# A change to a kernel

A Trainium2 kernel in Tile. Each change is traced through the code before it is run; then its result is given, and at the end why.

## The inputs

From the reference program:

~~~python
D_MODEL = 2048
BATCH = 1
SEQ = 512
DEPTH = 1
CHUNK = 64
MIX_WIDTH = D_MODEL
POOL_WIDTH = MIX_WIDTH // 2
POOL_WINDOWS = (2, 4, 8, 16)
POOL_GROUP = POOL_WIDTH // len(POOL_WINDOWS)
HGRN_WIDTH = MIX_WIDTH - POOL_WIDTH
HGRN_HEAD_DIM = 128
HGRN_HEADS = HGRN_WIDTH // HGRN_HEAD_DIM
IN_WIDTH = POOL_WIDTH + 4 * HGRN_WIDTH
D_FF = 4 * D_MODEL
EPS = 1e-6
kernel_name = "hybrid_pool_hgrn2_sandwich_block"
_drawn_inputs = setup_inputs
def setup_inputs(seed: int = 0) -> dict:
    key = jax.random.key(seed)
    ks = jax.random.split(key, 16)
    f32 = jnp.float32
    nrm = lambda k, s, sc: jax.random.normal(k, s, f32) * sc
    gain = lambda k, s: 1.0 + 0.05 * jax.random.normal(k, s, f32)
    return {
        "x": jax.random.normal(ks[0], (BATCH, SEQ, D_MODEL), f32),
        "w_in": nrm(ks[1], (DEPTH, D_MODEL, IN_WIDTH), D_MODEL ** -0.5),
        "pool_w": nrm(ks[2], (DEPTH, len(POOL_WINDOWS), POOL_GROUP, POOL_GROUP), POOL_GROUP ** -0.5),
        "pool_b": nrm(ks[3], (DEPTH, len(POOL_WINDOWS), POOL_GROUP), 0.02),
        "pool_scale": gain(ks[4], (DEPTH, POOL_WIDTH)),
        "lb_logits": nrm(ks[5], (DEPTH + 1, HGRN_WIDTH), 0.5),
        "hgrn_norm_w": gain(ks[6], (DEPTH, HGRN_WIDTH)),
        "w_out": nrm(ks[7], (DEPTH, MIX_WIDTH, D_MODEL), MIX_WIDTH ** -0.5),
        "norm_mix_pre": gain(ks[8], (DEPTH, D_MODEL)),
        "norm_mix_post": gain(ks[9], (DEPTH, D_MODEL)),
        "norm_mlp_pre": gain(ks[10], (DEPTH, D_MODEL)),
        "norm_mlp_post": gain(ks[11], (DEPTH, D_MODEL)),
        "w_mlp_in": nrm(ks[12], (DEPTH, D_MODEL, D_FF), D_MODEL ** -0.5),
        "w_mlp_out": nrm(ks[13], (DEPTH, D_FF, D_MODEL), D_FF ** -0.5),
    }
def setup_inputs(seed=0):
    import zlib
    import numpy as np
    out = dict(_drawn_inputs(seed))
    spreads = {}
    factors = {'pool_b': 5.34}
    for name, (base, spread) in spreads.items():
        noise = np.random.default_rng([zlib.crc32(name.encode()), seed]).standard_normal(out[name].shape)
        drawn = base * np.exp(spread * noise) if base else spread * noise
        out[name] = __import__('jax').numpy.asarray(drawn.astype(out[name].dtype))
    for name, factor in factors.items():
        out[name] = (out[name] * factor).astype(out[name].dtype)
    return out
~~~

## The kernel

This version passes the check below. Parts that the changes do not touch are left out, as marked.

~~~python
from contextlib import ExitStack
import concourse.bass as bass
import concourse.tile as tile
from concourse import mybir
from concourse.masks import make_identity
from concourse._compat import with_exitstack
F32 = mybir.dt.float32
F32R = mybir.dt.float32r
U32 = mybir.dt.uint32
AF = mybir.ActivationFunctionType
ALU = mybir.AluOpType
AX = mybir.AxisListType
PSUM = bass.MemoryType.PSUM
P = 128
T = 512
NT = T // P
D = 2048
DFF = 8192
HW = 1024
EPS = 1e-6
PAD = 16
LEVELS = (1, 2, 4, 8, 16, 32, 64)
# ... lines 23 to 43 left out
):
# ... lines 45 to 48 left out
    const = ctx.enter_context(tc.tile_pool(name="const", bufs=1))
    small = ctx.enter_context(tc.tile_pool(name="small", bufs=2))
    pairs = ctx.enter_context(tc.tile_pool(name="pairs", bufs=6))
    wraw = ctx.enter_context(tc.tile_pool(name="wraw", bufs=2))
    wspl = ctx.enter_context(tc.tile_pool(name="wspl", bufs=2))
    dram = ctx.enter_context(tc.tile_pool(name="dram", bufs=1, space=bass.MemoryType.DRAM))
    psg_pool = tc.tile_pool(name="psg", bufs=4, space=PSUM)
    psg = psg_pool.__enter__()
    pss_pool = tc.tile_pool(name="pss", bufs=4, space=PSUM)
    pss = pss_pool.__enter__()
    hg = tc.tile_pool(name="hg", bufs=1)
    hgp = hg.__enter__()
    late = {}
    def junk_tile(shape, name, kind=F32):
        if "tp2" in late:
            return late["tp2"].tile(shape, kind, tag="junk", bufs=1, name=name)
        return hgp.tile(shape, kind, tag="junk", bufs=2, name=name)
    x2_dram = dram.tile([T, D], F32, name="x2_dram")
    h1_dram = dram.tile([DFF // 512, 2, P, 4, 256], F32, name="h1_dram")
    mix_dram = dram.tile([2, 2, 2, P, 4, 256], F32, name="mix_dram")
    sum_dram = {(n2, i, e): dram.tile([P, 4, 512], F32, name=f"ws{n2}{i}{e}")
                for n2 in range(2) for e in range(2) for i in (5, 6, 4, 7)}
    ident = const.tile([P, P], F32, name="ident")
    make_identity(nc, ident)
    ones = const.tile([P, P], F32, name="ones")
    nc.gpsimd.memset(ones, 1.0)
    ones_r = hgp.tile([P, P], F32R, name="ones_r")
    nc.vector.tensor_copy(ones_r, ones)
    masks = {}
    for m in LEVELS[:-2]:
        nb = 64 // m
        mk = hgp.tile([P, nb, m], F32, tag="mask_all", name=f"mask{m}")
        nc.gpsimd.memset(mk, 1.0)
        nc.gpsimd.affine_select(out=mk, in_=mk, compare_op=ALU.is_ge, fill=0.0,
                                base=0, pattern=[[-2 * m, nb], [0, m]], channel_multiplier=1)
        nc.gpsimd.affine_select(out=mk, in_=mk, compare_op=ALU.is_ge, fill=0.0,
                                base=m - 1, pattern=[[2 * m, nb], [0, m]], channel_multiplier=-1)
        masks[m] = hgp.tile([P, 16 // m, m], F32, name=f"qmask{m}")
        for r in range(0, P, 32):
            nc.gpsimd.tensor_copy(masks[m][r:r + 32], mk[r:r + 32, r // (2 * m):(r + 32) // (2 * m)])
    near_id = hgp.tile([P, 32], F32, name="near_id")
    for r in range(0, P, 32):
        nc.gpsimd.tensor_copy(near_id[r:r + 32], ident[r:r + 32, r:r + 32])
    edge = {}
    for w in (2, 4, 8, 16):
        e = hgp.tile([P, w], F32, name=f"edge{w}")
        for c in range(w):
            nc.gpsimd.memset(e[:, c:c + 1], float(w) / float(c + 1))
        edge[w] = e
    voff = {"npre": 0, "mpre": 16, "hnw": 32, "pscale": 40, "lb0": 48, "lb1": 56, "pb": 64}
    vec = const.tile([P, 72], F32, name="vec")
    nc.sync.dma_start(vec, vecs)
    neg_hnw = const.tile([P, 8], F32, name="neg_hnw")
    nc.gpsimd.tensor_scalar(out=neg_hnw, in0=vec[:, 32:40], scalar1=-1.0, scalar2=None, op0=ALU.mult)
    eps_t = const.tile([P, 1], F32, name="eps_t")
    nc.vector.memset(eps_t, 4.0 * EPS)
    warm = const.tile([P, 1], F32, name="warm")
    nc.scalar.activation(out=warm, in_=ones[:, 0:1], func=AF.Sqrt)
    def vcol(nm, i):
        return vec[:, voff[nm] + i:voff[nm] + i + 1]
    def vcols(nm, n):
        return vec[:, voff[nm]:voff[nm] + n]
    def rsqrt_tiny(dst, m_ap, n):
        s = small.tile([P, n], F32, name="rs_s")
        nc.scalar.activation(out=s, in_=m_ap, func=AF.Sqrt)
        nc.vector.reciprocal(out=dst, in_=s)
        t = small.tile([P, n], F32, name="rs_t")
        nc.vector.tensor_tensor(out=t, in0=dst, in1=dst, op=ALU.mult)
        nc.vector.tensor_tensor(out=t, in0=t, in1=m_ap, op=ALU.mult)
        nc.vector.tensor_scalar(out=t, in0=t, scalar1=-0.5, scalar2=1.5, op0=ALU.mult, op1=ALU.add)
        nc.vector.tensor_tensor(out=dst, in0=dst, in1=t, op=ALU.mult)
    def mean_eps(dst, ss, n):
        nc.vector.tensor_scalar(out=dst, in0=ss, scalar1=1.0 / n, scalar2=EPS, op0=ALU.mult, op1=ALU.add)
    def row_bcast(dst, col):
# ... lines 123 to 126 left out
        else:
            parts, left = [small.tile([P, NT], F32R, name=f"rb_c{k}") for k in range(2)], ones_r
# ... lines 129 to 135 left out
        ps = pss.tile([P, T], F32, tag="s", name="rb_ps")
        for k, dg in enumerate(dgs):
            nc.tensor.matmul(ps, left, dg.rearrange("p a b -> p (a b)"), start=k == 0, stop=k == len(dgs) - 1)
        nc.scalar.copy(out=dst, in_=ps)
    class Clock:
        def __init__(self):
            self.tasks = []
        def add(self, gen, wait=0):
            self.tasks.append([wait, gen])
        def tick(self):
            for tk in list(self.tasks):
                if tk[0] > 0:
                    tk[0] -= 1
                if tk[0] == 0:
                    try:
                        tk[0] = next(tk[1])
                    except StopIteration:
                        self.tasks.remove(tk)
        def drain(self):
            while self.tasks:
                self.tick()
# ... lines 157 to 161 left out
    def w_dma(pieces=1):
        g = w_dma_gen(pieces)
        if pieces > 1:
            return g
        next(g, None)
    def w_dma_gen(pieces):
        i = wnext["dma"]
        if i >= len(wlist):
            if behind["dma"]:
                behind["dma"].pop(0)()
            return
        wnext["dma"] += 1
        ap, br, bc = wlist[i]
        raw = wraw.tile([P, 4, 512], F32, tag="raw", name=f"wr{i}")
        src = ap[br, bc]
        wtiles[i] = raw
        n = 4 // pieces
        for k in range(0, 4, n):
            nc.sync.dma_start(raw[:, k:k + n, :], src[:, k:k + n, :])
            yield
    def plain_block(n2, a, b, e):
        return w_out[2 + e if a == 1 else e, 2 * n2 + b - 1]
    def flat_block(t):
        return t.rearrange("p a b -> p (a b)")
    def sum_steps(n2):
        for i, src, plus in ((5, (1, 1), (1, 2)), (6, 5, (2, 2)), (4, 6, (2, 1)), (7, (2, 2), (1, 2))):
            for e in range(2):
                s_ = sum_dram[n2, src, e] if type(src) is int else plain_block(n2, *src, e)
                yield nc.sync.dma_start(flat_block(sum_dram[n2, i, e]), flat_block(s_), max_dma_last_dim=2048)
            for e in range(2):
                yield nc.gpsimd.dma_start(flat_block(sum_dram[n2, i, e]), flat_block(plain_block(n2, *plus, e)),
                                          accum_op=ALU.add, max_dma_last_dim=2048)
    def all_sums():
        for n2 in range(2):
            yield from sum_steps(n2)
    weight_sums = all_sums()
    def w_split_gen(pieces):
        i = wnext["split"]
        if i >= len(wlist):
            if behind["split"]:
                yield from behind["split"].pop(0)()
            return
        wnext["split"] += 1
        raw = wtiles[i]
        hi = wspl.tile([P, 4, 512], F32R, tag="hi", name=f"wh{i}")
        lo = wspl.tile([P, 4, 512], F32R, tag="lo", name=f"wl{i}")
# ... lines 208 to 216 left out
    def w_split(pieces=2):
        for _ in w_split_gen(pieces):
            pass
    def new_pair(nm):
        t = pairs.tile([P, 2, 4, 512], F32R, tag="pp", name=nm)
        return t[:, 0], t[:, 1]
    unit_no = [0]
    def take_unit():
        i = unit_no[0]
        unit_no[0] += 1
        while wnext["split"] <= i:
            w_split()
            w_dma()
        return wtiles.pop(i)
    def first_block(banks, act, w, kt):
        (ah, al), (wh, wl) = act, w
        for oi, (l, r) in enumerate(((wh, ah), (wh, al), (wl, ah))):
            for j in range(4):
                nc.tensor.matmul(banks[j], l[:, kt, j * P:(j + 1) * P], r[:, kt, :], start=oi == 0, stop=False)
# ... lines 236 to 248 left out
    def new_banks(name):
        return [psg.tile([P, 512], F32, tag="g", name=f"{name}_{j}") for j in range(4)]
# ... lines 251 to 339 left out
    NC = DFF // 512
    xT = [new_pair(f"xT{u}") for u in range(4)]
    ss_x = const.tile([P, NT, 2], F32, name="ss_x")
    rstd1 = const.tile([P, NT], F32, name="rstd1")
    rbc = const.tile([P, T], F32, name="rbc")
    xts = []
    for u in range(4):
        xt = hgp.tile([P, NT, 512], F32, tag=("Q", "K", "V", "ST")[u], name=f"xt{u}")
# ... lines 348 to 357 left out
    for k in range(2):
        xr = pairs.tile([P, 2, D], F32, tag="pp", name=f"xrow{k}")
        for t in range(2):
            x_rows.append(xr[:, t])
    def load_rows(*ts):
        for t in ts:
            nc.sync.dma_start(x_rows[t], x2d[t * P:(t + 1) * P, :])
    def keep_warm(n):
        ps = pss.tile([P, P], F32, tag="s", name="warm_ps")
        for _ in range(n):
            nc.tensor.matmul(ps, ident, ones, start=True, stop=True)
    keep_warm(10)
    def feed_x(u, kt):
        ph, pl = xT[u]
        src = xts[u][:, kt, :]
        gain = vcol("npre", u * 4 + kt)
        if (u, kt) == (0, 0):
            nc.vector.tensor_scalar(out=ph[:, kt, :], in0=src, scalar1=gain, scalar2=None, op0=ALU.mult)
        else:
            nc.scalar.activation(out=ph[:, kt, :], in_=src, func=AF.Copy, scale=gain)
        nc.vector.scalar_tensor_tensor(out=pl[:, kt, :], in0=src, scalar=gain, in1=ph[:, kt, :].bitcast(F32),
                                       op0=ALU.mult, op1=ALU.subtract)
    def norm1():
        for t in range(4):
            for h in range(2):
                half = x_rows[t][:, h * 1024:(h + 1) * 1024]
                nc.scalar.activation(out=half, in_=half, func=AF.Square, accum_out=ss_x[:, t, h:h + 1])
        ssr = small.tile([P, NT], F32, name="ssr")
        nc.vector.tensor_reduce(out=ssr, in_=ss_x, axis=AX.X, op=ALU.add)
        mean_eps(ssr, ssr, D)
        rsqrt_tiny(rstd1, ssr, NT)
        return row_bcast(rbc, rstd1)
    lbv = hgp.tile([P, 8], F32, name="lbv")
    nomlb = hgp.tile([P, 8], F32, name="nomlb")
    omlb = hgp.tile([P, 8], F32, name="omlb")
    def lower_bound_task():
        mx = small.tile([P, 8], F32, name="lb_mx")
        e0 = small.tile([P, 8], F32, name="lb_e0")
        e1 = small.tile([P, 8], F32, name="lb_e1")
# ... lines 397 to 407 left out
    MX = {}
    def mixed_room(nm):
        MX[nm] = pairs.tile([P, 2, 8, 256], F32R, tag="pp", name=f"mx{nm}")
    def mixed(i, e):
        nm, h = {(1, 0): ("12a", 0), (2, 0): ("12a", 1), (4, 0): ("4", 0), (4, 1): ("4", 1),
                 (1, 1): ("12b", 0), (2, 1): ("12b", 1)}[i, e]
        return MX[nm][:, :, 4 * h:4 * h + 4]
    def stash(c, q, k, src, scales, room=None):
        sg = (junk_tile([P, 512], "signed") if room is None else room).rearrange("p (t s) -> p t s", t=2)
        for t in range(2):
            nc.scalar.activation(out=sg[:, t], in_=src[:, t * 256:(t + 1) * 256], func=AF.Copy,
                                 scale=scales[(t + 1 + q) % 2])
        nc.scalar.dma_start(mix_dram[c, q].rearrange("t p k s -> p t k s")[:, :, k, :], sg)
    def pool_chunk(c, tags):
        st = {}
        UW = PAD + T
        def evac(j, bank):
            if j == 0:
                st["U"] = hgp.tile([P, 4, UW], F32, tag=tags[0], name=f"pu{c}")
                nc.gpsimd.memset(st["U"][:, :, 0:PAD], 0.0)
                st["pw"] = hgp.tile([P, 2, 2, 256], F32, tag="ST", name=f"pw{c}")
                nc.sync.dma_start(st["pw"], pool_w[0, 2 * c:2 * c + 2].rearrange("g (ct p) o -> p g ct o", p=P))
            if c:
                nc.vector.tensor_tensor(out=st["U"][:, j, PAD:], in0=bank, in1=rbc, op=ALU.mult)
            else:
                nc.scalar.copy(out=st["U"][:, j, PAD:], in_=bank)
        def task():
            U = st["U"]
# ... lines 436 to 439 left out
            A = hgp.tile([P, 4, UW], F32, tag=tags[1], name=f"pa{c}")
            B = hgp.tile([P, 4, UW], F32, tag=tags[2], name=f"pb{c}")
            def add(dst, src, sh, lo, sl):
                nc.vector.tensor_tensor(out=dst[:, sl, lo:], in0=src[:, sl, lo:], in1=src[:, sl, lo - sh:UW - sh],
                                        op=ALU.add)
            def diff(g, w, s):
                sl = slice(2 * g, 2 * g + 2)
                nc.vector.tensor_tensor(out=s[:, sl, PAD:PAD + w], in0=s[:, sl, PAD:PAD + w],
                                        in1=edge[w].unsqueeze(1).to_broadcast([P, 2, w]), op=ALU.mult)
                nc.vector.scalar_tensor_tensor(out=s[:, sl, PAD:], in0=s[:, sl, PAD:], scalar=1.0 / w,
                                               in1=U[:, sl, PAD:], op0=ALU.mult, op1=ALU.subtract)
            lo2, hi2 = slice(0, 2), slice(2, 4)
            pw = hgp.tile([P, 2, 2, 2, 256], F32R, tag="K", name=f"ps{c}")
# ... lines 453 to 457 left out
            def split(g, sl, s):
                nc.scalar.copy(out=dh, in_=s[:, sl, PAD:])
                nc.vector.tensor_tensor(out=dl, in0=s[:, sl, PAD:], in1=dh.bitcast(F32), op=ALU.subtract)
            def maps(g):
                for o in range(2):
                    ps = pss.tile([P, 512], F32, tag="s", name="pps")
                    for ct in range(2):
                        wh, wl = (pw[:, k, g, ct, o * P:(o + 1) * P] for k in range(2))
                        nc.tensor.matmul(ps, wh, dh[:, ct], start=ct == 0, stop=False)
                        nc.tensor.matmul(ps, wh, dl[:, ct], start=False, stop=False)
                        nc.tensor.matmul(ps, wl, dh[:, ct], start=False, stop=ct == 1)
                    j = 2 * g + o
                    y = U[:, j, PAD:]
                    nc.vector.tensor_scalar(out=y, in0=ps, scalar1=vcol("pb", 4 * c + j),
                                            scalar2=vcol("pscale", 4 * c + j), op0=ALU.add, op1=ALU.mult)
                    if c == 0:
# ... lines 474 to 508 left out
    class Hgrn:
        def __init__(self, c):
            self.c = c
        def evac_f(self, j, bank):
            if j == 0:
                self.F = hgp.tile([P, 4, T], F32, tag="F", name=f"F{self.c}")
            nc.vector.tensor_tensor(out=self.F[:, j, :], in0=bank, in1=rbc, op=ALU.mult)
        def gates(self):
            self.K = hgp.tile([P, 4, T], F32, tag="K", name=f"K{self.c}")
# ... lines 518 to 528 left out
        def evac_q(self, j, bank):
            if j == 0:
                self.Q = hgp.tile([P, 4, T], F32, tag="Q", name=f"Q{self.c}")
            nc.vector.tensor_tensor(out=self.Q[:, j, :], in0=bank, in1=rbc, op=ALU.mult)
            if j == 0:
                clock.add(chain(self.scores, self.states), 2)
        def evac_v(self, t, bank):
            if t == 0:
                self.V = hgp.tile([P, NT, 512], F32, tag="V", name=f"V{self.c}")
            nc.scalar.activation(out=self.V[:, t, :], in_=bank, func=AF.Copy, scale=rstd1[:, t:t + 1])
        def evac_g(self, t, bank):
            if t == 0:
                self.G = hgp.tile([P, NT, 512], F32, tag="K", name=f"G{self.c}")
            nc.scalar.activation(out=self.G[:, t, :], in_=bank, func=AF.Sigmoid, scale=rstd1[:, t:t + 1])
        def scores(self):
            F, Q, K = self.F, self.Q, self.K
            self.ST = hgp.tile([P, 4, NT, P], F32, tag="ST", name=f"ST{self.c}")
            self.near = hgp.tile([P, 4, NT, 32], F32, tag="near", name=f"near{self.c}")
            pr = hgp.tile([P, 4, T], F32, tag="V", name=f"pr{self.c}")
            def near_sums(pr, n):
                ps = pss.tile([P, 4, NT, n], F32, tag="s", name="cps")
                for h in range(4):
                    src = pr[:, h].rearrange("p (w r x) -> p r w x", w=NT, r=4)
                    for r in range(4):
                        rs = slice(32 * r, 32 * r + 32)
                        nc.tensor.matmul(ps[rs, h], ones[:, 0:32], src[:, r], start=True, stop=True)
                return ps.rearrange("p h w x -> p (h w) x")
            for hp in range(2):
                hs = slice(2 * hp, 2 * hp + 2)
# ... lines 558 to 567 left out
            self.merge_near(1, next1.unsqueeze(3))
            nc.gpsimd.memset(self.ST, 0.0)
            self.decay(1, slice(0, 4))
            yield 2
# ... lines 572 to 576 left out
        def level(self, m):
            Q, K = self.Q, self.K
# ... lines 579 to 582 left out
            for h in range(4):
                if h % nh == 0:
                    tiles.append(pss.tile([P, nh, NT, nb, i], F32, tag="s", name="lps"))
# ... lines 586 to 596 left out
            if m <= 16:
                self.merge_near(m, tiles[0].rearrange("p h w b i -> p (h w) b i"))
                return
            for k, ps in enumerate(tiles):
                dst = self.ST[:, nh * k:nh * k + nh].rearrange("p h w t -> p (h w) t")
                src = ps.rearrange("p h w b i -> p (h w) (b i)")
                for r in range(0, P, 2 * m):
                    rs = slice(r, r + m)
                    nc.scalar.copy(out=dst[rs, :, r + m:r + 2 * m], in_=src[rs])
        def merge_near(self, m, src):
            dst = self.near.rearrange("p h w (b two i) -> p (h w) b two i", two=2, i=m)
            nc.vector.copy_predicated(dst[:, :, :, 1, :],
                                      masks[m].bitcast(U32).unsqueeze(1).to_broadcast([P, 16, 16 // m, m]), src)
        def place_near(self):
            for r in range(0, P, 32):
                rs = slice(r, r + 32)
                nc.gpsimd.tensor_copy(self.ST[rs, :, :, rs].rearrange("p h w t -> p (h w) t"),
                                      self.near[rs].rearrange("p h w t -> p (h w) t"))
        def decay(self, m, hs):
            NB = (hs.stop - hs.start) * T // (2 * m)
            Qv, Kv, Fv = (x[:, hs].rearrange("p h (b two i) -> p (h b) two i", two=2, i=m)
                          for x in (self.Q, self.K, self.F))
            nc.vector.tensor_tensor(out=Qv[:, :, 1, :], in0=Qv[:, :, 1, :],
                                    in1=Fv[:, :, 0, m - 1:m].to_broadcast([P, NB, m]), op=ALU.mult)
            nc.vector.tensor_tensor(out=Kv[:, :, 0, :], in0=Kv[:, :, 0, :],
                                    in1=Fv[:, :, 1, m - 1:m].to_broadcast([P, NB, m]), op=ALU.mult)
            nc.vector.tensor_tensor(out=Fv[:, :, 1, m - 1:m], in0=Fv[:, :, 1, m - 1:m],
                                    in1=Fv[:, :, 0, m - 1:m], op=ALU.mult)
        def states(self):
            self.S = []
            kts = {}
            for h in range(5):
                if h < 4:
                    tp = pss.tile([P, NT, P], F32, tag="s", name="ktps")
                    for w in range(3):
                        nc.tensor.transpose(out=tp[:, w, :], in_=self.K[:, h, w * P:(w + 1) * P], identity=ident)
                    kts[h] = hgp.tile([P, 3, P], F32, tag="KT", bufs=2, name="kt")
                    nc.scalar.copy(out=kts[h], in_=tp[:, 0:3, :])
                if h:
                    g = h - 1
                    kv = pss.tile([P, NT, P], F32, tag="s", name="kvps")
# ... lines 638 to 640 left out
                    S = hgp.tile([P, 3, P], F32, tag=f"S{g}", name=f"S{self.c}_{g}")
# ... lines 642 to 648 left out
        def outputs(self):
            c = self.c
            ssh = small.tile([P, 4, NT], F32, name="ssh")
            for h in range(4):
                hs = slice(h * P, (h + 1) * P)
                po = pss.tile([P, NT, P], F32, tag="s", name="po")
# ... lines 655 to 665 left out
            rh = small.tile([P, 4, NT], F32, name="rh")
# ... lines 667 to 674 left out
            for h in range(4):
                ps = pss.tile([P, 512], F32, tag="s", name="ops")
                for w in range(NT):
                    nc.tensor.transpose(out=ps[:, w * P:(w + 1) * P], in_=self.G[:, w, h * P:(h + 1) * P],
                                        identity=ident)
                g = vcol("hnw", 4 * c + h)
                if c == 0:
                    a = mixed(1, 0)
                    nc.scalar.activation(out=a[:, 0, h], in_=ps[:, 0:256], func=AF.Copy, scale=g)
                    nc.vector.scalar_tensor_tensor(out=a[:, 1, h], in0=ps[:, 0:256], scalar=g,
                                                   in1=a[:, 0, h].bitcast(F32), op0=ALU.mult, op1=ALU.subtract)
                neg_g = neg_hnw[:, 4 * c + h:4 * c + h + 1]
                if c == 0:
                    stash(c, 0, h, ps, (g, neg_g), self.Q[:, h, :])
                else:
                    for i, scale, ts in ((6, neg_g, slice(0, 256)), (7, g, slice(256, 512))):
                        nc.scalar.activation(out=SR[1][:, TERM[i], h], in_=ps[:, ts], func=AF.Copy, scale=scale)
                yield 1
    hgr = [Hgrn(0), Hgrn(1)]
    pe0, pt0 = pool_chunk(0, ("F", "Q", "V"))
    pe1, pt1 = pool_chunk(1, ("F", "Q", "V"))
    evacs = {U0: pe0, U1: pe1}
    for c in range(2):
        evacs[(F0, F1)[c]] = hgr[c].evac_f
        evacs[(Q0, Q1)[c]] = hgr[c].evac_q
        evacs[(V0, V1)[c]] = hgr[c].evac_v
        evacs[(G0, G1)[c]] = hgr[c].evac_g
    def chain(*gens):
        for g in gens:
            yield from g()
    first = {}
    ss_m = const.tile([P, NT, 4], F32, name="ss_m")
    X, YZ, HI, LO, A = {}, {}, {}, {}, {}
    late["Y"], ring = [], []
    def late_pools():
        clock.drain()
        hg.__exit__(None, None, None)
        yp = ctx.enter_context(tc.tile_pool(name="yp", bufs=2))
        tp2 = ctx.enter_context(tc.tile_pool(name="tp2", bufs=3))
        late["tp2"], late["yp"] = tp2, yp
        late["Y"].append(yp.tile([P, NT, 1024], F32, tag="Y", name="YR"))
        ring.append(yp.tile([P, 2, 2, 4, 256], F32R, tag="Y", name="ring1"))
        YZ[0] = tp2.tile([P, 4, 512], F32, tag="big", bufs=1, name="YZ0")
        late["wpost"] = [tp2.tile([P, 1024], F32, tag="tmp", bufs=4, name=f"wpost{h}") for h in range(2)]
    def load_wpost(h):
        nc.sync.dma_start(late["wpost"][h], norm_mix_post[0:1, h * 1024:(h + 1) * 1024].broadcast_to([P, 1024]))
    def yrow(t, c0, c1):
        k = c0 // 1024
        return late["Y"][k][:, t, c0 - 1024 * k:c1 - 1024 * k]
    def half_root(y, m, ss):
        nc.scalar.activation(out=y, in_=ss, func=AF.Sqrt, scale=4.0 / D, bias=eps_t)
        nc.vector.tensor_scalar(out=m, in0=ss, scalar1=-4.0 / D, scalar2=-4.0 * EPS, op0=ALU.mult, op1=ALU.add)
        nc.vector.reciprocal(out=y, in_=y)
    def row_rstd(t):
        ss = small.tile([P, 1], F32, name="sst")
        m = small.tile([P, 1], F32, name="msq")
        y = small.tile([P, 1], F32, name="rt_y")
        r = small.tile([P, 1], F32, name="rt")
        nc.vector.tensor_reduce(out=ss, in_=ss_m[:, t, :], axis=AX.X, op=ALU.add)
        half_root(y, m, ss)
        nc.vector.scalar_tensor_tensor(out=r, in0=y, scalar=m, in1=y, op0=ALU.mult, op1=ALU.mult)
        nc.vector.scalar_tensor_tensor(out=r, in0=r, scalar=3.0, in1=y, op0=ALU.add, op1=ALU.mult)
        return r
    ss2 = const.tile([P, NT, 2], F32, name="ss2")
    rstd2 = const.tile([P, NT], F32, name="rstd2")
    def rows_rstd(t0):
        ss = small.tile([P, 2], F32, name="sst2")
        m = small.tile([P, 2], F32, name="msq2")
        y = small.tile([P, 2], F32, name="rt_y2")
        r = small.tile([P, 2], F32, name="rt2")
        nc.vector.tensor_reduce(out=ss, in_=ss_m[:, t0:t0 + 2, :], axis=AX.X, op=ALU.add)
        half_root(y, m, ss)
        nc.vector.tensor_tensor(out=r, in0=y, in1=y, op=ALU.mult)
        nc.vector.tensor_tensor(out=r, in0=r, in1=m, op=ALU.mult)
        nc.vector.scalar_tensor_tensor(out=r, in0=r, scalar=3.0, in1=y, op0=ALU.add, op1=ALU.mult)
        return [r[:, k:k + 1] for k in range(2)]
    def load_xr(i):
        xr = pairs.tile([P, 2, D], F32, tag="pp", name=f"xr{i}")
        for k in range(2):
            t = 2 * i + k
            nc.sync.dma_start(xr[:, k], x2d[t * P:(t + 1) * P, :])
            late["xr", t] = xr[:, k]
    def residual(t, us=range(4)):
        for u in us:
            cs = slice(u * 512, (u + 1) * 512)
            yv = yrow(t, cs.start, cs.stop)
            nc.vector.scalar_tensor_tensor(out=yv, in0=yv, scalar=late["rt", t // 2 * 2][t % 2],
                                           in1=late["xr", t][:, cs], op0=ALU.mult, op1=ALU.add)
    def keep_x2(t, hs=(0, 1)):
        n_out = (2, 2, 1, 0)[t]
        for h in hs:
            dst = out2d if h >= 2 - n_out else x2_dram
            nc.sync.dma_start(dst[t * P:(t + 1) * P, h * 1024:(h + 1) * 1024], late["Y"][h][:, t])
    def norm2_task():
        for group in (((0, 1), (0, 0)), ((1, 1), (1, 0)), ((2, 1), (3, 1)), ((2, 0),), ((3, 0),)):
            for t, h in group:
                yv = late["Y"][h][:, t]
                nc.scalar.activation(out=yv, in_=yv, func=AF.Square, accum_out=ss2[:, t, h:h + 1])
            yield 1
        ssr = small.tile([P, NT], F32, name="ssr")
        nc.vector.tensor_reduce(out=ssr, in_=ss2, axis=AX.X, op=ALU.add)
        mean_eps(ssr, ssr, D)
        rsqrt_tiny(rstd2, ssr, NT)
        yield from row_bcast(rbc, rstd2)
        late["rbc2"] = True
    NP = DFF // 1024
    ORDER = (1, 2, 5, 3, 6, 7, 4)
    order = [(0, 1), (0, 2), (1, 2)] + [(0, i) for i in ORDER[2:]] + [(1, i) for i in ORDER if i != 2]
    order += [(g, i) for g in range(2, 2 * NP) for i in ORDER]
    slots = [(g, i, q) for g, i in order for q in range(2)]
# ... lines 785 to 790 left out
    def w_block(g, a, b, q):
        if g < NP:
            return w_mlp_in[2 * (a - 1) + q, 2 * g + b - 1]
        return w_mlp_out[2 * (g - NP) + a - 1, 2 * q + b - 1]
    def load_x(x):
        if x < 4 * NP:
            nc.sync.dma_start(X[x % 3], w_block(x // 2, 1, 1, x % 2))
    def load_yz(n):
        if n < len(yz_blocks):
            nc.sync.dma_start(YZ[n % 2], w_block(*yz_blocks[n]))
    def split_gen(k):
# ... lines 802 to 814 left out
        if more:
            def add():
                nc.gpsimd.dma_start(raw, w_block(g, *more, q), accum_op=ALU.add)
            if k == 1:
                held.append(add)
# ... lines 820 to 825 left out
    held = []
    def w_split_all(k):
        for _ in split_gen(k):
            pass
    def begin_x(x):
        X[x] = wraw.tile([P, 4, 512], F32, tag="raw", name=f"X{x}")
        load_x(x)
    def new_act(i, pool=None, tag="pp"):
        A[i] = (pool or pairs).tile([P, 2, 8, 256], F32R, tag=tag, name=f"a{i}")
    def split_in(i, q, src, neg=False):
        a = A[i][:, :, 4 * q:4 * q + 4]
        if neg:
            nc.scalar.activation(out=a[:, 0], in_=src, func=AF.Copy, scale=-1.0)
            nc.vector.scalar_tensor_tensor(out=a[:, 1], in0=src, scalar=-1.0, in1=a[:, 0].bitcast(F32),
                                           op0=ALU.mult, op1=ALU.subtract)
        else:
            nc.scalar.copy(out=a[:, 0], in_=src)
            nc.vector.tensor_tensor(out=a[:, 1], in0=src, in1=a[:, 0].bitcast(F32), op=ALU.subtract)
    def to_sum(dst, src, op):
        nc.vector.tensor_tensor(out=dst, in0=dst, in1=src, op=op)
    RM = {}
    def raw_in(tp, kh, q):
        if (tp, kh) == (2, 2):
            if q not in RM:
                RM[q] = tp2.tile([P, 4, 256], F32, tag="tmp", bufs=4, name=f"A22{q}")
            return RM[q]
        return RM[tp, kh][:, 4 * q:4 * q + 4]
    def feed_in(tp, u, engine):
        dst = raw_in(tp, 1 + u // 2, u % 2)
        for k2 in range(2):
            ps = pss.tile([P, 2, 256], F32, tag="s", name="fps")
            for k in range(2):
                c = u * 512 + (2 * k2 + k) * P
                for t in range(2):
                    nc.tensor.transpose(out=ps[:, k, t * P:(t + 1) * P],
                                        in_=yrow(2 * tp - 2 + t, c, c + P), identity=ident)
            g0 = u * 4 + 2 * k2
            if engine == "act":
                for k in range(2):
                    nc.scalar.activation(out=dst[:, 2 * k2 + k], in_=ps[:, k], func=AF.Copy,
                                         scale=vcol("mpre", g0 + k))
            else:
                gain = vec[:, voff["mpre"] + g0:voff["mpre"] + g0 + 2].unsqueeze(2).to_broadcast([P, 2, 256])
                nc.vector.tensor_tensor(out=dst[:, 2 * k2:2 * k2 + 2], in0=ps, in1=gain, op=ALU.mult)
    SR = {}
    def load_terms(e, *terms):
        for i in terms:
            nc.sync.dma_start(SR[e][:, TERM[i]], mix_dram[e, *{7: (0, 1), 5: (1, 1), 6: (0, 0), 3: (1, 0)}[i]])
    TERM = {7: 0, 5: 1, 6: 2, 3: 3}
    def new_terms(e):
        SR[e] = pairs.tile([P, 4, 4, 256], F32, tag="pp", name=f"terms{e}")
    def add_term(e, i, j):
        nc.vector.tensor_tensor(out=SR[e][:, TERM[i]], in0=SR[e][:, TERM[i]], in1=SR[e][:, TERM[j]], op=ALU.add)
    def split_into(a, src, neg=False):
        if neg:
            nc.scalar.activation(out=a[:, 0], in_=src, func=AF.Copy, scale=-1.0)
            nc.vector.scalar_tensor_tensor(out=a[:, 1], in0=src, scalar=-1.0, in1=a[:, 0].bitcast(F32),
                                           op0=ALU.mult, op1=ALU.subtract)
        else:
            nc.scalar.copy(out=a[:, 0], in_=src)
            nc.vector.tensor_tensor(out=a[:, 1], in0=src, in1=a[:, 0].bitcast(F32), op=ALU.subtract)
    def split_plain(i):
        split_into(mixed(i, 1), SR[1][:, TERM[{1: 6, 2: 3, 4: 5}[i]]], i != 2)
    S, sums_made = {}, [0]
    def split_sum(n2, i, e):
        k = sums_made[0] % 2
        sums_made[0] += 1
        S[n2, i, e] = ring[-1][:, k]
        split_into(S[n2, i, e], SR[e][:, TERM[i]], i == 7)
    def first_sums():
        new_terms(0)
        load_terms(0, 7, 5, 6, 3)
        yield 3
        for i, j in ((5, 7), (7, 6), (6, 5), (3, 6)):
            add_term(0, i, j)
            yield 1
        ring.append(pairs.tile([P, 2, 2, 4, 256], F32R, tag="pp", name="ring0"))
        for i in (5, 3):
            split_sum(0, i, 0)
            yield 1
    first["sums"] = first_sums
    mslots = [(0, i, e) for e in range(2) for i in ORDER]
    mslots += [(1, i, e) for i in ORDER for e in range(2)]
    n_mix = len(mslots)
    def load_mix(m):
        n2, i, e = mslots[m]
        src = plain_block(n2, *{1: (1, 1), 2: (2, 1), 3: (2, 2)}[i], e) if i < 4 else sum_dram[n2, i, e]
        nc.sync.dma_start(MW[(m + 1) % 3], src)
    def mix_split_gen(m):
# ... lines 915 to 932 left out
    MW = {}
    def begin_mix(q):
        MW[1 - q] = X[1 - q] = wraw.tile([P, 4, 512], F32, tag="raw", name=f"X{1 - q}")
        if q == 0:
            MW[2] = hgp.tile([P, 4, 512], F32, tag="F", name="MZ")
            load_mix(0)
            load_mix(1)
        else:
            load_mix(2)
    behind["dma"] = [lambda: begin_mix(0), lambda: begin_mix(1)]
    def first_mix_split():
        HI[0] = wspl.tile([P, 4, 512], F32R, tag="hi", name="mh0")
        LO[0] = wspl.tile([P, 4, 512], F32R, tag="lo", name="ml0")
        return mix_split_gen(0)
# ... lines 947 to 961 left out
    HI[1] = wspl.tile([P, 4, 512], F32R, tag="hi", name="mh1")
    LO[1] = wspl.tile([P, 4, 512], F32R, tag="lo", name="ml1")
    oa, og = ([psg.tile([P, 512], F32, tag="g", name=f"o{nm}{h}") for h in range(2)] for nm in "ag")
    def products_mix(m, hook):
        n2, i, e = mslots[m]
        bank = oa if i in (1, 6, 7, 4) else og
        hi, lo = HI[m % 2], LO[m % 2]
        a = S[n2, i, e] if i in (5, 3, 6, 7) else mixed(i, e)
        begins, ends_ = i in (1, 2, 5) and (n2 == 0 or e == 0), n2 == 0 or e == 1
        for h in range(2):
            for kt in range(4):
# ... lines 973 to 977 left out
    def evac_half(m, h):
        n2, i, e = mslots[m]
        if n2 and e == 0:
            return
        bank = (oa if i in (1, 6, 7, 4) else og)[h]
        tp, b = {1: (1, 1), 2: (1, 1), 5: (2, 2), 3: (1, 2), 6: (1, 2), 7: (2, 2), 4: (2, 1)}[i]
        t, n = 2 * tp - 2 + h, 2 * n2 + b - 1
        yv = yrow(t, n * 512, (n + 1) * 512)
        second = n2 == 0 and e == 1
        src = bank
        if i in (1, 5, 3, 4) and not second:
            if m == 3:
                nc.vector.tensor_copy(yv, bank)
                return
            if i != 4 or n2 == 0:
                nc.scalar.copy(out=yv, in_=bank)
                return
        else:
            nc.vector.tensor_tensor(out=yv, in0=yv, in1=bank, op=ALU.subtract if i in (6, 7) else ALU.add)
            src = yv
        if (n2, e) == (0, 0) or (second and i not in (2, 6, 7, 4)):
            return
        def square_of():
            junk = junk_tile([P, 512], "junk")
            nc.scalar.activation(out=junk, in_=src, func=AF.Square, accum_out=ss_m[:, t, n:n + 1])
        if h == 0 or m == n_mix - 1:
            square_of()
        else:
            squares.append(square_of)
        wp = late["wpost"][n2][:, (b - 1) * 512:b * 512]
        def weigh():
            nc.vector.tensor_tensor(out=yv, in0=src, in1=wp, op=ALU.mult)
        if n2 and i == 4:
            weighs.insert(h, weigh)
        else:
            weighs.append(weigh)
    weighs, squares = [], []
    def run_weighs(most=8):
        for _ in range(min(most, len(weighs))):
            weighs.pop(0)()
    def yx_room():
        yx = pairs.tile([P, 2, 2048], F32, tag="pp", name="YX")
        X[2], YZ[1] = (yx[:, h].rearrange("p (a b) -> p a b", a=4) for h in range(2))
        RM[1, 1] = yx[:, 0].rearrange("p (a b) -> p a b", a=8)
        load_yz(1)
    def ru_room():
        ru = pairs.tile([P, 2, 8, 256], F32, tag="pp", name="RU")
        RM[2, 1], RM[1, 2] = ru[:, 0], ru[:, 1]
    def rstd_of(t0):
        late["rt", t0] = rows_rstd(t0)
    def begin_mixing():
        late["Y"].append(pairs.tile([P, NT, 1024], F32, tag="pp", name="YL"))
        new_terms(1)
        load_terms(1, 5, 3)
    def second_rooms():
        late_pools()
        MW[2] = YZ[0]
        load_mix(10)
        load_wpost(0)
    def second_terms():
        mixed_room("12b")
        split_plain(2)
        split_plain(1)
    def sum_step(*args):
        return lambda: split_sum(*args)
    def add_step(*args):
        return lambda: add_term(1, *args)
    def add_by_dma(i, j):
        nc.gpsimd.dma_start(SR[1][:, TERM[i]], SR[1][:, TERM[j]], accum_op=ALU.add)
    mplan = {
        0: ([begin_mixing], []),
        3: ([sum_step(0, 6, 0)], []),
        4: ([sum_step(0, 7, 0)], []),
        5: ([], [lambda: split_plain(4), lambda: add_by_dma(5, 7), lambda: add_by_dma(7, 6)]),
        6: ([second_terms, second_rooms], []),
        7: ([add_step(6, 5)], []),
        8: ([sum_step(0, 5, 1)], [add_step(3, 6)]),
        9: ([sum_step(0, 3, 1), lambda: load_wpost(1)], []),
        10: ([sum_step(0, 6, 1)], []),
        11: ([sum_step(0, 7, 1)], []),
        14: ([sum_step(1, 5, 0)], []),
        15: ([sum_step(1, 5, 1)], []),
        19: ([sum_step(1, 3, 0)], []),
        20: ([lambda: load_xr(0), sum_step(1, 3, 1)], []),
        21: ([sum_step(1, 6, 0)], []),
        22: ([sum_step(1, 6, 1)], []),
        23: ([sum_step(1, 7, 0)], []),
        24: ([sum_step(1, 7, 1), run_weighs, yx_room], []),
        25: ([lambda: load_xr(1), lambda: rstd_of(0)], [lambda: residual(0, (0, 1)), lambda: residual(1, (0, 1))]),
        26: ([lambda: new_act(1)], [lambda: residual(0, (2, 3)), lambda: residual(1, (2, 3)), ru_room]),
        27: ([lambda: feed_in(1, 0, "act"), lambda: split_first(0), lambda: split_first(1)],
             [lambda: feed_in(1, 1, "act"), lambda: split_in(1, 1, raw_in(1, 1, 1)), lambda: keep_x2(0),
              lambda: keep_x2(1)]),
    }
    def split_first(k2):
        ks = slice(2 * k2, 2 * k2 + 2)
        src, a = raw_in(1, 1, 0)[:, ks], A[1][:, :, ks]
        nc.scalar.copy(out=a[:, 0], in_=src)
        nc.vector.tensor_tensor(out=a[:, 1], in0=src, in1=a[:, 0].bitcast(F32), op=ALU.subtract)
    for m in range(n_mix):
        before, amid = mplan.get(m, ([], []))
        def mhook(h):
            if m < n_mix - 1:
                evac_half(m, h)
            if h == 0:
                for f in amid:
                    f()
            if m == n_mix - 1:
                evac_half(m, h)
            for _ in range((2 - 2 * h) if m in (3, 4) else 1):
                clock.tick()
# ... lines 1089 to 1099 left out
    PA, PG = og, oa
    def spl(i, q, tp, kh, neg=False):
        return lambda: split_in(i, q, raw_in(tp, kh, q), neg)
    def acc(dst, src, op, q):
        return lambda: to_sum(raw_in(*dst, q), raw_in(*src, q), op)
    def s7(q):
        return acc((1, 1), (2, 1), ALU.subtract, q)
    def s1(q):
        return acc((2, 1), (2, 2), ALU.subtract, q)
    def s2(q):
        return lambda: nc.vector.tensor_tensor(out=raw_in(2, 1, q), in0=raw_in(2, 2, q), in1=raw_in(1, 1, q),
                                               op=ALU.add)
    def s3(q):
        return acc((1, 2), (2, 1), ALU.subtract, q)
    def feed_step(tp, u, engine):
        return lambda: feed_in(tp, u, engine)
    tmp = {}
    def new_tmp(i):
        tmp[i] = tp2.tile([P, 4, 256], F32, tag="tmp", bufs=4, name=f"t{i}")
    def new_pm():
        PM.extend(pss.tile([P, 512], F32, tag="s", name=f"pm{h}") for h in range(2))
    def keep_pm():
        new_tmp("next")
        for h in range(2):
            nc.scalar.copy(out=tmp["next"][:, 2 * h:2 * h + 2], in_=PM[h].rearrange("p (a b) -> p a b", a=2))
    PM = []
    plan = {
        0: ([], [run_weighs, lambda: rstd_of(2), feed_step(1, 2, "act"), feed_step(1, 3, "dve")]),
        1: ([lambda: new_act(2), spl(2, 0, 1, 2)], [lambda: residual(2)]),
        2: ([spl(2, 1, 1, 2)], [lambda: residual(3), lambda: held.pop(0)(), lambda: clock.add(norm2_task(), 2)]),
        3: ([], [feed_step(2, 0, "act"), feed_step(2, 1, "act")]),
        4: ([feed_step(2, 2, "act"), feed_step(2, 3, "act"), s7(0), s1(0), new_pm],
# ... lines 1132 to 1175 left out
    def finish_in(i, tp, c):
        t = tmp[i]
        rb = rbc[:, (tp - 1) * 256:tp * 256].unsqueeze(1).to_broadcast([P, 4, 256])
        nc.vector.scalar_tensor_tensor(out=t, in0=t, scalar=0.0, in1=rb, op0=ALU.max, op1=ALU.mult)
        yield
        nc.scalar.activation(out=t, in_=t, func=AF.Square)
        nc.gpsimd.dma_start(h1_dram[c, tp - 1], t)
    def run_ends():
        for e in list(ends):
            if next(e, "end") == "end":
                ends.remove(e)
# ... lines 1187 to 1191 left out
        def half(banks, s_):
            if s_ is None:
                return banks[h].rearrange("p (a b) -> p a b", a=2)
            return banks[h][:, :, s_ * 256:(s_ + 1) * 256]
        def add(j, banks, sign=ALU.add, parts=(0, 1)):
            t = tmp[j][:, 2 * h:2 * h + 2]
            for s_ in (parts if wide else (None,)):
                nc.vector.tensor_tensor(out=t, in0=t, in1=half(banks, s_), op=sign)
        def take(j, banks):
            nc.scalar.copy(out=tmp[j][:, 2 * h:2 * h + 2], in_=half(banks, 0 if wide else None))
            if wide:
                add(j, banks, parts=(1,))
# ... lines 1204 to 1239 left out
    M = {}
    n_in = 14 * NP
    last_in = n_in - 14
    def begin_out(d):
        if d == 1:
            M["r"] = pairs.tile([P, 2, 2, 4, 256], F32, tag="pp", name="r")
            load_r(0)
        elif d == 3:
            M["12"] = pairs.tile([P, 2, 2, 4, 256], F32R, tag="pp", name="o12")
            AO[1], AO[2] = M["12"][:, 0], M["12"][:, 1]
        elif d == 5:
            t = pairs.tile([P, 2, 2, 4, 256], F32R, tag="pp", name="o53")
            AO[5], AO[3] = t[:, 0], t[:, 1]
        elif d == 7:
            M["y1"] = yp.tile([P, 2, D], F32, tag="Y", name="YT1")
        elif d == 9:
            M["y2"] = pairs.tile([P, 2, D], F32, tag="pp", name="YT2")
        elif d == 11:
            t = pairs.tile([P, 2, 2, 4, 256], F32R, tag="pp", name="o67")
            AO[6], AO[7] = t[:, 0], t[:, 1]
        elif d == 13:
            t = yp.tile([P, 2, 2, 4, 256], F32R, tag="Y", name="o4")
            AO[4] = t[:, 0]
    AO = {}
    def load_r(p):
        if p < NP:
            for h in range(2):
                nc.sync.dma_start(M["r"][:, h].rearrange("p a j t -> p a (j t)"),
                                  h1_dram[2 * p + h].rearrange("a p j t -> p a (j t)"))
    def r_block(tp, kh):
        return M["r"][:, kh - 1, tp - 1]
    def split_a(i, src):
        a = AO[i]
        nc.scalar.copy(out=a[:, 0], in_=src)
        nc.vector.tensor_tensor(out=a[:, 1], in0=src, in1=a[:, 0].bitcast(F32), op=ALU.subtract)
    SO = {}
    def sum_a(dst, a, b, op):
        if dst not in SO:
            SO[dst] = tp2.tile([P, 4, 256], F32, tag="tmp", bufs=4, name=f"S{dst}")
        nc.vector.tensor_tensor(out=SO[dst], in0=a if a is not None else SO[1 - dst],
                                in1=b if b is not None else SO[1 - dst], op=op)
# ... lines 1281 to 1299 left out
    def run_pend(k, most=2):
        for _ in range(most):
            if pend and pend[0][3] <= k:
                p, i, f, _at = pend.pop(0)
                f()
                if i:
                    ready.add((p, i))
    for k in range(n_in):
        g = slots[k][0]
        before, amid = plan.get(k, ([], []))
        def hook(n):
            if n == 0:
                if "rbc2" in late:
                    run_ends()
            if n == 1:
                evac_in(k, 0)
                for f in amid:
                    f()
# ... lines 1318 to 1329 left out
        if k == n_first - 1:
# ... lines 1331 to 1333 left out
            psm_pool = tc.tile_pool(name="psm", bufs=1, space=PSUM, reuse_waits="tile")
            psm = psm_pool.__enter__()
            ps_in = [psm.tile([P, 2, 512], F32, name=f"ps{q}") for q in range(4)]
            PA, PG = ps_in[2:4], ps_in[0:2]
    psm_pool.__exit__(None, None, None)
    pso_pool = tc.tile_pool(name="pso", bufs=1, space=PSUM, reuse_waits="tile")
    pso = pso_pool.__enter__()
    al = [pso.tile([P, 2, 512], F32, name=f"al{q}") for q in range(2)]
    ga = [pso.tile([P, 2, 512], F32, name=f"ga{q}") for q in range(2)]
    def products(k, hk=None):
        g, i, q = slots[k]
        bank = (al if i in (1, 6, 7, 4) else ga)[q]
        a, hi, lo = AO[i], HI[k % 2], LO[k % 2]
        for h, kt in hk or [(h, kt) for kt in range(4) for h in range(2)]:
            ts = slice(h * P, (h + 1) * P)
            for oi, (l, r) in enumerate(((0, hi), (0, lo), (1, hi))):
                nc.tensor.matmul(bank[h] if type(bank) is list else bank[:, h, :], a[:, l, kt, ts], r[:, kt, :],
                                 start=i in (1, 2, 5) and kt == 0 and oi == 0,
                                 stop=kt == 3 and oi == 2, skip_group_check=True)
    TARGET = {1: (1, 1, 1), 2: (1, 1, 1), 5: (2, 2, 1), 3: (1, 2, 1), 6: (1, 2, -1), 7: (2, 2, -1), 4: (2, 1, 1)}
    FIRST, LAST = (1, 5, 3, 4), (2, 6, 7, 4)
    def y_rows(t):
        return M["y1" if t < 2 else "y2"][:, t % 2]
# ... lines 1357 to 1372 left out
            def rest():
                for h in range(2):
                    square(2 * tp - 2 + h, n)
                wp = M["wpost"][:, cs].unsqueeze(1).to_broadcast([P, 2, 512])
                nc.vector.tensor_tensor(out=yv, in0=yv, in1=wp, op=ALU.mult)
            later.append(rest)
    def square(t, n):
        junk = junk_tile([P, 512], "junk")
        nc.scalar.activation(out=junk, in_=y_rows(t)[:, n * 512:(n + 1) * 512], func=AF.Square,
                             accum_out=ss_m[:, t, n:n + 1])
    def run_later():
        for f in later:
            f()
        later.clear()
    later = []
    def add_scaled(t, c0, src, factor):
        y = y_rows(t)[:, c0:c0 + 1024]
        for part, at in src:
            nc.scalar.activation(out=y[:, at], in_=part, func=AF.Copy, scale=factor)
        nc.gpsimd.dma_start(out2d[t * P:(t + 1) * P, c0:c0 + 1024], y, accum_op=ALU.add)
    def tail(k):
        rt = {}
        def cols(n):
            return slice(n * 512, (n + 1) * 512)
        def src(t, n):
            return M["yw", n][:, t % 2] if n in (0, 2) else y_rows(t)[:, cols(n)]
        def add_bank(t, n):
            y = y_rows(t)[:, cols(n)]
            nc.vector.tensor_tensor(out=y, in0=y, in1=al[n // 2][t % 2], op=ALU.add)
        def weigh(t, n):
            nc.vector.tensor_tensor(out=M["yw", n][:, t % 2], in0=y_rows(t)[:, cols(n)], in1=M["wpost"][:, cols(n)],
                                    op=ALU.mult)
        def whole(t, n):
            nc.vector.scalar_tensor_tensor(out=y_rows(t)[:, cols(n)], in0=src(t, n), scalar=rt[t],
                                           in1=M["xs", t][:, cols(n)], op0=ALU.mult, op1=ALU.add)
        def store(t, n0, n1, queue):
            cs = slice(n0 * 512, n1 * 512)
            queue.dma_start(out2d[t * P:(t + 1) * P, cs], y_rows(t)[:, cs])
        def rows_of(h, kts):
            return [(h, kt) for kt in kts]
        products(k, rows_of(0, range(4)))
        products(k, rows_of(1, (0, 1)))
        w_split_all(k + 1)
        steps.pop(0)()
        steps.pop(0)()
        evac_out(k - 1)
        add_bank(2, 0)
# ... lines 1420 to 1447 left out
    def load_xs(t, tl):
        M["xs", t] = tl
        w = D if t == 3 else D // 2
        nc.sync.dma_start(tl[:, 0:w], x2_dram[t * P:(t + 1) * P, 0:w])
    def flat(tl):
        return tl.rearrange("p a b c -> p (a b c)")
    base = len(slots) - 14
    steps = []
    for k in range(n_in, len(slots) - 2):
        g, i, q = slots[k]
        assert (g - NP, i) in ready
        if k == base:
            pso_pool.__exit__(None, None, None)
            pso = ctx.enter_context(tc.tile_pool(name="psl", bufs=1, space=PSUM, reuse_waits="tile"))
            al = [[pso.tile([P, 512], F32, name=f"la{q}{h}") for h in range(2)] for q in range(2)]
            ga = [pso.tile([P, 2, 512], F32, name=f"lg{q}") for q in range(2)]
# ... lines 1464 to 1474 left out
        elif d == 4:
# ... lines 1476 to 1478 left out
            for n in (0, 2):
                M["yw", n] = tp2.tile([P, 2, 512], F32, tag="tmp", bufs=4, name=f"yw{n}")
        if d == 10:
            factors = rows_rstd(0)
            for t in range(2):
                for c0 in (0, 1024):
                    steps.append(lambda t=t, c0=c0: add_scaled(
                        t, c0, ((y_rows(t)[:, c0:c0 + 1024], slice(0, 1024)),), factors[t]))
            steps.pop(0)()
        elif d == 11:
            steps.pop(0)()
            break
        evac_out(k)
    tail(len(slots) - 2)
_INS = ['x', 'w_in', 'pool_w', 'pool_b', 'pool_scale', 'lb_logits', 'hgrn_norm_w', 'w_out',
        'norm_mix_pre', 'norm_mix_post', 'norm_mlp_pre', 'norm_mlp_post', 'w_mlp_in', 'w_mlp_out']
def kernel(**inputs):
# ... lines 1496 to 1500 left out
    for name in _INS:
# ... lines 1502 to 1507 left out
        args.append(nc.dram_tensor(f"in_{name}", a.shape, mybir.dt.from_np(a.dtype), kind="ExternalInput").ap())
# ... lines 1509 to 1511 left out
    for name, a in (("x_t", x_t), ("vecs", np.ascontiguousarray(np.concatenate(cols).T))):
        arrays[f"in_{name}"] = a
        args.append(nc.dram_tensor(f"in_{name}", a.shape, mybir.dt.from_np(a.dtype), kind="ExternalInput").ap())
    args.append(nc.dram_tensor("out_0", (1, T, D), F32, kind="ExternalOutput").ap())
# ... lines 1516 to 1520 left out
~~~

## The check

Each version is built for the chip and then run in the instruction-level simulator with its race detector on. The run must end, and the outputs must be finite and agree with the reference within bounds. A version can fail by a data race, a semaphore race, a deadlock, NaN or inf, wrong values, a read of memory that it has not written, or a refusal by the build. The simulator fills memory that was never written with NaN and refuses most reads of bytes that still belong to an earlier tile. Tile gives a tile its slot at its first write; tiles of one tag take their slots in the order in which the code first writes them, while other ready work may be reordered; a deadlock over slots is found when the kernel is built. The race detector takes semaphore waits and drains, with what follows from them, as order. Queue order serves between TensorE's matmuls and transposes, except in the row-tile case below; on another engine it does not order a compute instruction's write after an earlier compute instruction's read, whatever the distance. It also counts as data races, when nothing orders them, two engines on one PSUM bank and 32-partition quadrant, reads included; two matmuls from different row tiles of one tiling mode into one bank and quadrant; and two Pool instructions in which different Q7 cores both read or both write the same 16 partitions, the cores being counted from each operand's start partition. A wait on an engine's compute instruction covers its earlier compute instructions. Most reads of SBUF or PSUM bytes last written under another tensor's name are refused, padding included.

## Change 1, to the kernel above

~~~diff
--- before.py
+++ after.py
@@ -689,6 +689,9 @@
                 else:
                     for i, scale, ts in ((6, neg_g, slice(0, 256)), (7, g, slice(256, 512))):
                         nc.scalar.activation(out=SR[1][:, TERM[i], h], in_=ps[:, ts], func=AF.Copy, scale=scale)
+                    SR["early"] = self.Q[:, :, 0:256]
+                    nc.vector.scalar_tensor_tensor(out=self.Q[:, h, 0:256], in0=ps[:, 256:512], scalar=g,
+                                                   in1=SR[1][:, TERM[5], h], op0=ALU.mult, op1=ALU.add)
                 yield 1
     hgr = [Hgrn(0), Hgrn(1)]
     pe0, pt0 = pool_chunk(0, ("F", "Q", "V"))
@@ -891,7 +894,8 @@
         k = sums_made[0] % 2
         sums_made[0] += 1
         S[n2, i, e] = ring[-1][:, k]
-        split_into(S[n2, i, e], SR[e][:, TERM[i]], i == 7)
+        src = SR["early"] if (n2, i, e) == (0, 5, 1) else SR[e][:, TERM[i]]
+        split_into(S[n2, i, e], src, i == 7)
     def first_sums():
         new_terms(0)
         load_terms(0, 7, 5, 6, 3)
@@ -1036,22 +1040,27 @@
         load_wpost(0)
     def second_terms():
         mixed_room("12b")
+        split_plain(1)
         split_plain(2)
-        split_plain(1)
+        add_early()
     def sum_step(*args):
         return lambda: split_sum(*args)
     def add_step(*args):
         return lambda: add_term(1, *args)
-    def add_by_dma(i, j):
-        nc.gpsimd.dma_start(SR[1][:, TERM[i]], SR[1][:, TERM[j]], accum_op=ALU.add)
+    def add_early():
+        t = SR[1][:, TERM[6]]
+        nc.vector.tensor_tensor(out=t, in0=t, in1=SR["early"], op=ALU.add)
+    def keep_early():
+        nc.gpsimd.dma_start(SR[1][:, TERM[5]], SR["early"])
+    def seventh_sum():
+        nc.gpsimd.dma_start(SR[1][:, TERM[7]], SR[1][:, TERM[6]], accum_op=ALU.add)
     mplan = {
         0: ([begin_mixing], []),
         3: ([sum_step(0, 6, 0)], []),
         4: ([sum_step(0, 7, 0)], []),
-        5: ([], [lambda: split_plain(4), lambda: add_by_dma(5, 7), lambda: add_by_dma(7, 6)]),
+        5: ([seventh_sum], [lambda: split_plain(4), keep_early, sum_step(0, 5, 1)]),
         6: ([second_terms, second_rooms], []),
-        7: ([add_step(6, 5)], []),
-        8: ([sum_step(0, 5, 1)], [add_step(3, 6)]),
+        7: ([add_step(3, 6)], []),
         9: ([sum_step(0, 3, 1), lambda: load_wpost(1)], []),
         10: ([sum_step(0, 6, 1)], []),
         11: ([sum_step(0, 7, 1)], []),
~~~

### Trace

**Step 1. The hunks in order.**
- `outputs`, c == 1: names `SR["early"] = self.Q[:, :, 0:256]` and adds a VectorE op per head. It reads PSUM `ps[:, 256:512]` and `SR[1][:, TERM[5], h]`, and writes `self.Q[:, h, 0:256]` (tag "Q", pool hg).
- `split_sum`: for (0, 5, 1) the source is `SR["early"]`. The destination is still `ring[-1][:, k]`.
- `second_terms`: `split_plain(1)` comes before `split_plain(2)`, and then `add_early()` is called.
- `add_by_dma` is gone. `add_early`, `keep_early` and `seventh_sum` are new, on `SR[1]` terms 6, 5 and 7.
- `mplan`: m=5 gets `seventh_sum` before the products, then `split_plain(4)`, `keep_early`, `sum_step(0, 5, 1)` amid them. m=7 gets `add_step(3, 6)`. m=8 has no entry.

**Step 2. The new op in `outputs`.** Is it legal and initialised? It has one PSUM input, one SBUF input, a [P,1] pointer scalar, and fp32 output in SBUF. The Trainium skill's PSUM page allows a VectorE instruction one PSUM tensor input. Shapes are [P,256] on all sides. `SR[1]` is made by `begin_mixing` at m=0, which also runs `load_terms(1, 5, 3)`. The existing TERM[6] and TERM[7] writes in the same branch need `SR[1]` as well, so the object exists by then. Tile orders the op after the load. ScalarE reads the same `ps`, and Tile's bank tracking serialises the two engines. Part of `outputs` is left out (the product loop with `po`). Any earlier reader of `self.Q` there gets a tracked dependency, and the whole product loop over heads precedes this loop in the code. This closes.

**Step 3. The algebra.** Call the initial terms a5, a6, a7, a3. In the old code T5 became a5+a7, T7 became a7+a6, T6 became a6+a5+a7 and T3 became a3+a6+a5+a7. In the new code early = g·ps[256:512] + a5 = a7+a5. `seventh_sum` gives T7 = a7+a6 before T6 changes. `split_plain(4)` reads the raw T5, and only then does `keep_early` overwrite it with a5+a7. `split_plain(1)` reads the raw T6, then `add_early` makes T6 = a6+a5+a7. `split_plain(2)` reads the raw T3, and m=7 adds T6 to it. The later reads at m=9, 10, 11, 15, 20, 22 and 24 find the same sums. The values agree.

**Step 4. Have all heads been written before m=5?** The old `add_by_dma(5, 7)` and `add_by_dma(7, 6)` ran amid m=5, at h == 0, ahead of that hook's `clock.tick()`. `seventh_sum` runs ahead of the same products, and the printed hook code has no tick in between. The clock stands where it stood, unless the left-out loop lines differ. T7 was already needed in full there. This closes on the printed lines.

**Step 5. The pool exit.** `SR["early"]` lives in hg, which `late_pools` closes at m=6. The plan is `6: ([second_terms, second_rooms], [])`, so `add_early` in `second_terms` is written before the exit in `second_rooms`. The other readers, `keep_early` and the split, are at m=5. `split_sum` at m=15 has n2=1 and reads T5 in `SR[1]`. There is no read of early after the exit.

**Step 6. The DMAs.** `seventh_sum` is an accumulating fp32 DMA from GpSimd, which the Trainium skill's DMA page assigns to that engine. Its operands are TERM[7] and TERM[6], so `add_early`'s later write of TERM[6] is a tracked write after read. `keep_early` writes TERM[5] after the tracked read by `split_plain(4)`. Source shape [P,4,256] matches the destination. This closes.

**Step 7. Where does S[0,5,1] now live?** Count `sums_made`: (0,5,0) k=0; (0,3,0) k=1; m=3 (0,6,0) k=0; m=4 (0,7,0) k=1; the fifth is (0,5,1), k=0. Previously the fifth ran at m=8, after `late_pools` at m=6 had done `ring.append(yp.tile(... name="ring1"))`. Now it runs at m=5, when `ring[-1]` is still `ring0`, a `pairs` tile of tag "pp". Is k=0 free to overwrite? `mslots` puts (0,6,0) at m=4, its last reader, and that precedes m=5. The content is safe. The lifetime is another matter: `mslots[9]` is (0,5,1), so `ring0` is read by `products_mix(9)`. Before the change its last read was (0,7,0) at m=5.

**Step 8. Does tag "pp" have room?** `pairs` has bufs=6. Tiles alive at m=6:
- mx12a: `mixed(1, 0)` and `mixed(2, 0)` are read at m=14 and m=16.
- mx4: (4,0) at m=6, (4,1) at m=13, and both again at m=26 and 27.
- terms0: `split_sum(1, 5, 0)` reads it at m=14, and the sums at 19, 21 and 23 follow.
- terms1: read until m=24.
- YL: `late["Y"][0]`, read through `residual` and later.
- ring0: now read until m=9.

That makes six. `mixed_room("12b")` at m=6 asks for a seventh "pp" tile, first written by `split_plain(1)`. In the passing code that seventh took the slot of `ring0`, free after m=5. Now every one of the six slots has a reader at m=9 or later.

**Step 9. Could m=9 run first and free it?** `mslots[7]` is (0,1,1) and `mslots[8]` is (0,2,1), and their operands are `mixed(1, 1)` and `mixed(2, 1)`, both in mx12b. Product m=8 (i=2) uses `og`, and so does m=9 (i=5). The begin flag `i in (1, 2, 5)` opens a new group in the banks that m=8 filled, and the results of m=8 must be taken out by `evac_half` first. So m=9 waits on the evacuation of m=8, that on the matmuls of m=8, those on mx12b, mx12b on the release of `ring0`, and that release on m=9. The cycle closes, and no reordering of independent work breaks it. Part of `products_mix` is left out, but its printed lines fix bank and operand.

**Step 10. The remaining places.** S[0,3,1] at m=9 is the sixth sum, k=1, in ring1. (0,6,1) takes k=0 and (0,7,1) k=1. (0,3,1)'s product at m=10 precedes the overwrite at m=11, so these are unaffected. The m=7 add has its T6 from m=6.

**Step 11. Weighing.** The arithmetic, the reads of early and the DMA order all hold. The one fault is the longer life of `ring0`. It makes seven tiles live under a tag with six slots, in a cycle through matmuls m=8 and m=9. It does not depend on timing and should be met when the slots are assigned, before any simulation. The forecast is a deadlock over the slots of tag "pp", found at the build.

Verdict before the run: it deadlocks (chance of passing: 4 in 100).

### Result

The version deadlocked.

~~~text
DeadlockException: Deadlock detected!
Tile mx12b_4206 (needed by I-4207, InstActivation from kernel.py::884) is waiting for a slot of tag 'pp' of pool 'pairs' (bufs=6); all of that tag's slots are held by YL_3912, mx12a_655, mx4_604, ring0_3834, terms0_3727, terms1_3913.
If the tiles on a line above must be live at the same time, raise bufs= for their tag or give some of them another tag.
  line 1525, in kernel: with tile.TileContext(nc) as tc:
~~~

## Trying a fix

Steps 7 to 9 found it: mx12b_4206 finds all six slots of 'pp' held, one by ring0_3834, into which m=5 splits S[0,5,1] for m=9. The split must follow ring1's creation at m=6, with a source outside hg: T5, filled by keep_early.

~~~diff
--- before.py
+++ after.py
@@ -895,6 +895,5 @@
         sums_made[0] += 1
         S[n2, i, e] = ring[-1][:, k]
-        src = SR["early"] if (n2, i, e) == (0, 5, 1) else SR[e][:, TERM[i]]
-        split_into(S[n2, i, e], src, i == 7)
+        split_into(S[n2, i, e], SR[e][:, TERM[i]], i == 7)
     def first_sums():
         new_terms(0)
@@ -1059,7 +1058,8 @@
         3: ([sum_step(0, 6, 0)], []),
         4: ([sum_step(0, 7, 0)], []),
-        5: ([seventh_sum], [lambda: split_plain(4), keep_early, sum_step(0, 5, 1)]),
+        5: ([seventh_sum], [lambda: split_plain(4), keep_early]),
         6: ([second_terms, second_rooms], []),
         7: ([add_step(3, 6)], []),
+        8: ([sum_step(0, 5, 1)], []),
         9: ([sum_step(0, 3, 1), lambda: load_wpost(1)], []),
         10: ([sum_step(0, 6, 1)], []),
~~~

The last read of ring0 is again (0,7,0) at m=5, so mx12b can take its slot. The fifth sum takes half 0 of ring1 at m=8 and reads a5+a7 from T5 after the tracked copy. No tile is added, and early keeps its readers before hg closes. What remains is a second fault hidden by the build stop, such as an ordering fault among the rewritten terms; the printed lines show none. Chance of passing: 88 in 100.

The patched version passed the check.

The pass confirms that the patch cures the fault for the check, and the stop at the build is gone; the patched version was not run on a chip. Given up is the part that split (0, 5, 1) straight from `SR["early"]` at m=5: the split now comes at m=8 and also waits for `keep_early`'s copy. The two hunks ran together, so neither is proven alone.

## Why change 1 failed

A live tile holds one slot of its tag, and a new tile gets one only at its first write; where all are held, it must wait until an earlier tile has had its last use, read or write. That comes from Tile, and the cycle from the code. Before the change, `ring0` was done with after (0, 7, 0) at m=5, because the fifth sum was split at m=8, after `late_pools` had appended `ring1`. That order protected the first write of mx12b.

On a chip. The build stops while the instructions are being ordered, so no program exists and nothing reaches a chip.

The trace in hindsight. The trace's forecast was right. Steps 7 to 9 decided it, and they hold: the fifth sum lands in `ring0`, and mx12b is the seventh tile. Step 4 rested partly on left-out loop lines, and step 9 on the printed part of `products_mix`; the result agrees with the cycle. The patched version keeps the `outputs` op, `seventh_sum`, `keep_early`, `add_early` and the reordered `second_terms`, so its pass supports steps 2, 3 and 6 in the simulator. Step 5 holds for `add_early` and `keep_early`; the early split that it also counts is gone.

To carry over. When a step that writes through a "latest buffer" name such as `ring[-1]` is moved, check which tile the name then denotes. Then recount the tag's live tiles up to that value's last reader.
